# A change to a kernel

A Trainium2 kernel in Tile. Each change is traced through the code before it is run; then its result is given, and at the end why.

## The inputs

From the reference program:

~~~python
D_MODEL = 1024
BATCH = 1
SEQ = 2048
DEPTH = 1
D_PLE = 256
D_MIX = 2 * D_MODEL
ATT_HEADS = 16
ATT_KV_HEADS = 2
ATT_HEAD_DIM = 64
ATT_WIDTH = ATT_HEADS * ATT_HEAD_DIM
ATT_KV_WIDTH = ATT_KV_HEADS * ATT_HEAD_DIM
WINDOW = 128
BLOCK = 128
ROPE_DIM = ATT_HEAD_DIM // 4
ROPE_THETA = 500000.0
GLA_WIDTH = D_MIX - ATT_WIDTH
GLA_HEADS = 4
GLA_V_DIM = GLA_WIDTH // GLA_HEADS
GLA_K_DIM = GLA_V_DIM // 2
GLA_QK_WIDTH = GLA_HEADS * GLA_K_DIM
GLA_GATE_RANK = 16
GLA_GATE_NORMALIZER = 16.0
GLA_CHUNK = 64
EPS = 1e-6
SPLITS = (ATT_WIDTH, ATT_KV_WIDTH, ATT_KV_WIDTH,
          GLA_QK_WIDTH, GLA_QK_WIDTH, GLA_WIDTH,
          GLA_GATE_RANK,
          ATT_WIDTH, GLA_WIDTH)
D_IN_PROJ = sum(SPLITS)
kernel_name = 'hymba_swa_sink_gla_ple_block'
_first_inputs = setup_inputs
_drawn_inputs = setup_inputs
def setup_inputs(seed: int = 0) -> dict:
    key = jax.random.key(seed)
    ks = jax.random.split(key, 16)
    nrm = lambda k, shape, scale: jax.random.normal(k, shape, jnp.float32) * scale
    x = nrm(ks[0], (BATCH, SEQ, D_MODEL), 1.0)
    p = nrm(ks[1], (DEPTH, BATCH, SEQ, D_PLE), 1.0)
    positions = jnp.broadcast_to(jnp.arange(SEQ, dtype=jnp.int32), (BATCH, SEQ))
    return {
        'x': x,
        'p': p,
        'positions': positions,
        'norm_mix': 1.0 + nrm(ks[2], (DEPTH, D_MODEL), 0.02),
        'w_in': nrm(ks[3], (DEPTH, D_MODEL, D_IN_PROJ), D_MODEL ** -0.5),
        'attn_sinks': nrm(ks[4], (DEPTH, ATT_HEADS), 0.5),
        'w_gate_up': nrm(ks[5], (DEPTH, GLA_GATE_RANK, GLA_QK_WIDTH), GLA_GATE_RANK ** -0.5),
        'b_gate': nrm(ks[6], (DEPTH, GLA_QK_WIDTH), 0.1),
        'gla_norm': 1.0 + nrm(ks[7], (DEPTH, GLA_V_DIM), 0.02),
        'w_out': nrm(ks[8], (DEPTH, D_MIX, D_MODEL), D_MIX ** -0.5),
        'ple_norm': 1.0 + nrm(ks[9], (DEPTH, D_MODEL), 0.02),
        'w_ple_gate': nrm(ks[10], (DEPTH, D_MODEL, D_MODEL), D_MODEL ** -0.5),
        'w_ple_proj': nrm(ks[11], (DEPTH, D_PLE, D_MODEL), D_PLE ** -0.5),
        'final_norm': 1.0 + nrm(ks[12], (D_MODEL,), 0.02),
    }
def setup_inputs(seed=0):
    import zlib
    import numpy as np
    out = dict(_first_inputs(seed))
    spreads = {}
    factors = {'norm_mix': 3.774,
     'attn_sinks': 8.0,
     'b_gate': 3.459,
     'gla_norm': 7.882,
     'ple_norm': 8.0,
     'final_norm': 2.89}
    for name, (base, spread) in spreads.items():
        noise = np.random.default_rng([zlib.crc32(name.encode()), seed]).standard_normal(out[name].shape)
        drawn = base * np.exp(spread * noise) if base else spread * noise
        out[name] = __import__('jax').numpy.asarray(drawn.astype(out[name].dtype))
    for name, factor in factors.items():
        out[name] = (out[name] * factor).astype(out[name].dtype)
    return out
def setup_inputs(seed=0):
    import zlib
    import numpy as np
    out = dict(_drawn_inputs(seed))
    spreads = {}
    factors = {'attn_sinks': 25.338,
     'gla_norm': 8.595,
     'ple_norm': 200.0,
     'final_norm': 24.174,
     'p': 3.599,
     'w_ple_gate': 5.126,
     'w_ple_proj': 3.595}
    for name, (base, spread) in spreads.items():
        noise = np.random.default_rng([zlib.crc32(name.encode()), seed]).standard_normal(out[name].shape)
        drawn = base * np.exp(spread * noise) if base else spread * noise
        out[name] = __import__('jax').numpy.asarray(drawn.astype(out[name].dtype))
    for name, factor in factors.items():
        out[name] = (out[name] * factor).astype(out[name].dtype)
    return out
~~~

## The kernel

This version passes the check below. Parts that the changes do not touch are left out, as marked.

~~~python
import math
from contextlib import ExitStack
import numpy as np
import concourse.bass as bass
import concourse.tile as tile
from concourse import mybir
from concourse.masks import make_identity
from concourse._compat import with_exitstack
F32 = mybir.dt.float32
F32R = mybir.dt.float32r
BF16 = mybir.dt.bfloat16
I32 = mybir.dt.int32
U8 = mybir.dt.uint8
AF = mybir.ActivationFunctionType
ALU = mybir.AluOpType
AX = mybir.AxisListType
P = 128
S = 2048
D = 1024
KD = D // P
NT = S // P
HT = NT // 2
HTOK = HT * P
DPLE = 256
DIN = 5392
C_AQ, C_AK, C_AV = 0, 1024, 1152
C_GQ, C_GK, C_GV = 1280, 1792, 2304
C_GL, C_ZA, C_ZG = 3328, 3344, 4368
EPS = 1e-6
NEG = -1.0e30
THETA = 500000.0
SW = 272
# ... lines 33 to 38 left out
):
    nc = tc.nc
    act, dve, pool, pe = nc.scalar, nc.vector, nc.gpsimd, nc.tensor
    PSUM = bass.MemoryType.PSUM
    dram = ctx.enter_context(tc.tile_pool(name="dram", bufs=1, space=bass.MemoryType.DRAM))
    yts = [dram.tile([P, 16, P], F32, name=f"yts{t}") for t in range(NT)]
    hs = [dram.tile([P, D], F32, name=f"hs{t}") for t in range(NT)]
    cp = ctx.enter_context(tc.tile_pool(name="cp", bufs=1))
    psum = ctx.enter_context(tc.tile_pool(name="psum", bufs=2, space=PSUM))
    def pt(tag, shape=(P, 512), dtype=F32, bufs=2):
        return psum.tile(list(shape), dtype, name=tag, tag=tag, bufs=bufs)
    identr = cp.tile([P, P], F32R, name="identr")
    ident = identr.bitcast(F32)
    with tc.tile_pool(name="idp", bufs=1) as idp:
        ident0 = idp.tile([P, P], F32, name="ident0")
        make_identity(nc, ident0)
        dve.tensor_copy(identr, ident0)
    def split(h, l, src, eng=None):
        act.activation(h, src, AF.Copy)
        (eng or dve).tensor_tensor(l, src, h, op=ALU.subtract)
    def rms_scale(ss, n):
        r = small.tile([P, 1], F32, name="rms", tag="rms", bufs=4)
        pool.tensor_scalar(r, ss, 1.0 / n, EPS, op0=ALU.mult, op1=ALU.add)
        pool.tensor_tensor(r, r, mhalf, op=ALU.pow)
        return r
    small = ctx.enter_context(tc.tile_pool(name="small", bufs=2))
    mhalf = cp.tile([P, 1], F32, name="mhalf")
    dve.memset(mhalf, -0.5)
    def gemm(ps, lhs_h, lhs_l, rhs_h, rhs_l, nk):
        for k in range(nk):
            pe.matmul(ps, lhs_h(k), rhs_h(k), start=(k == 0), stop=False)
            pe.matmul(ps, lhs_h(k), rhs_l(k), start=False, stop=False)
            pe.matmul(ps, lhs_l(k), rhs_h(k), start=False, stop=(k == nk - 1))
    with ExitStack() as p1:
        kvp = p1.enter_context(tc.tile_pool(name="kvp", bufs=1))
        rawp = p1.enter_context(tc.tile_pool(name="rawp", bufs=3))
        wps = [p1.enter_context(tc.tile_pool(name=f"wp{i}", bufs=1)) for i in range(2)]
        up = p1.enter_context(tc.tile_pool(name="up", bufs=1))
        c1 = p1.enter_context(tc.tile_pool(name="c1", bufs=1))
        wk = p1.enter_context(tc.tile_pool(name="wk", bufs=1))
        uth = up.tile([P, KD, HTOK], F32R, name="uth")
        utl = up.tile([P, KD, HTOK], F32R, name="utl")
        kT = kvp.tile([P, 2, 2, (HT + 1) * P], F32R, name="kT")
        vs = kvp.tile([P, HT + 1, 2, 2, 64], F32R, name="vs")
        vd = kvp.tile([P, HT, 2, 2, 64], F32R, name="vd")
        gT = c1.tile([P, HTOK], F32R, name="gT")
        st = c1.tile([P, 4, 256], F32, name="st")
        dall = c1.tile([P, 4, NT, 2], F32, name="dall")
# ... lines 87 to 89 left out
        def w2(name, dtype=F32, shape=(P, 512)):
            return wk.tile(list(shape), dtype, name=name, tag="w2", bufs=6)
        def w4(name, dtype=F32, shape=(P, 1024)):
            return wk.tile(list(shape), dtype, name=name, tag="w4", bufs=4)
        def w1(name, dtype=F32, shape=(P, 256)):
            return wk.tile(list(shape), dtype, name=name, tag="w1", bufs=8)
        pmask = c1.tile([P, P], F32, name="pmask")
        umask = c1.tile([P, P], U8, name="umask")
        negc = c1.tile([P, 1], F32, name="negc")
        reset = c1.tile([P, 8, 64], F32, name="reset")
        sk = c1.tile([P, 16], F32, name="sk")
        nsk = c1.tile([P, 16], F32, name="nsk")
        bg = c1.tile([P, 4], F32, name="bg")
        gn = c1.tile([P, 256], F32, name="gn")
        wup = c1.tile([P, 512], F32R, name="wup")
        csC = c1.tile([P, NT, 16], F32, name="csC")
        csS = c1.tile([P, NT, 16], F32, name="csS")
        def constants():
# ... lines 108 to 136 left out
            pos_i = wk.tile([16, P], I32, name="pos_i", tag="w1", bufs=8)
            nc.scalar.dma_start(pos_i, pos.rearrange("(t p) -> t p", p=P))
            pos_f = wk.tile([16, P], F32, name="pos_f", tag="w1", bufs=8)
# ... lines 140 to 142 left out
            post = wk.tile([P, 16], F32, name="post", tag="w1", bufs=8)
            dve.tensor_copy(post, pp[:, 0:16])
            NF = 8
            ra_t = kvp.tile([P, 16, NT, NF], F32, name="ra_t", tag="pq", bufs=1)
            ki = w2("ki", I32, (P, NT, NF))
            if True:
# ... lines 149 to 169 left out
                PI = float(np.nextafter(np.float32(math.pi), np.float32(0)))
# ... lines 171 to 179 left out
        def rope(q, nh, t):
            cb = csC[:, t, :].unsqueeze(1).broadcast_to([P, nh, 16])
            s0 = csS[:, t, 0:8].unsqueeze(1).broadcast_to([P, nh, 8])
            s1 = csS[:, t, 8:16].unsqueeze(1).broadcast_to([P, nh, 8])
            a = wk.tile([P, 4, 16], F32, name="ra", tag="ra", bufs=2)[:, 0:nh, :]
            b = wk.tile([P, 4, 16], F32, name="rb", tag="rb", bufs=2)[:, 0:nh, :]
            dve.tensor_tensor(a, q[:, :, 0:16], cb, op=ALU.mult)
            dve.tensor_tensor(b[:, :, 0:8], q[:, :, 8:16], s0, op=ALU.mult)
            dve.tensor_tensor(b[:, :, 8:16], q[:, :, 0:8], s1, op=ALU.mult)
            dve.tensor_tensor(q[:, :, 0:16], a, b, op=ALU.add)
        w_v = w_in.rearrange("(k p) c -> p k c", p=P)
        slot = [0]
        def load_w(cols, fast=False):
# ... lines 193 to 195 left out
            wh = wp.tile([P, KD, SW], F32R, name="wh", tag="wh")
            wl = wp.tile([P, KD, SW], F32R, name="wl", tag="wl")
            for k0 in range(0, KD, 2):
                raw = rawp.tile([P, 2, SW], F32, name="raw", tag="raw")
# ... lines 200 to 207 left out
        def tok_gemm(ps, w, lt, c0, n):
            ts_ = slice(lt * P, lt * P + P)
            gemm(ps[:, 0:n], lambda k: uth[:, k, ts_], lambda k: utl[:, k, ts_],
                 lambda k: w[0][:, k, c0:c0 + n], lambda k: w[1][:, k, c0:c0 + n], KD)
        def tr_gemm(ps, w, c0, q):
            ts_ = slice(q * 512, q * 512 + 512)
            gemm(ps, lambda k: w[0][:, k, c0:c0 + P], lambda k: w[1][:, k, c0:c0 + P],
                 lambda k: uth[:, k, ts_], lambda k: utl[:, k, ts_], KD)
        chains = []
        def tick():
            for c in list(chains):
                if next(c, True):
                    chains.remove(c)
        def spawn(c):
            chains.append(c)
        nm = c1.tile([P, D], F32, name="nm")
        xts = {}
        def u_norm(half, lt):
            t = half * HT + lt
            xt = w4("xt")
            nc.sync.dma_start(xt, x[t * P:(t + 1) * P, :])
            junk = w2("junk", BF16, (P, 1024))
            ss = small.tile([P, 1], F32, name="ss", tag="ss", bufs=4)
            act.activation(junk, xt, AF.Square, accum_out=ss)
            rs = rms_scale(ss, D)
            xts[t] = (xt, rs)
        def u_scale(half, lt):
            xt, rs = xts[half * HT + lt]
            dve.scalar_tensor_tensor(xt, xt, rs, nm, op0=ALU.mult, op1=ALU.mult)
        def u_tr(half, lt):
            xt, _ = xts.pop(half * HT + lt)
            for g in range(2):
                tp = pt("t")
                for j in range(4):
                    pe.transpose(tp[:, j * P:(j + 1) * P], xt[:, (4 * g + j) * P:(4 * g + j + 1) * P], ident)
                split(uth[:, 4 * g:4 * g + 4, lt * P:(lt + 1) * P],
                      utl[:, 4 * g:4 * g + 4, lt * P:(lt + 1) * P],
                      tp.rearrange("p (k n) -> p k n", k=4))
        vraw_prev = [None]
        def carry_kv():
            act.activation(kT[:, :, :, 0:P], kT[:, :, :, HT * P:(HT + 1) * P], AF.Copy)
            act.activation(vs[:, 0], vs[:, HT], AF.Copy)
        def section_a(half, lt, w):
# ... lines 251 to 255 left out
            vr = wk.tile([P, 2, 64], F32, name="vr", tag="vr", bufs=2)
            dve.tensor_copy(vr, ps[:, 128:256].rearrange("p (h d) -> p h d", h=2))
            gl = wk.tile([P, 16], F32, name="gl", tag="gl", bufs=2)
# ... lines 259 to 288 left out
            dve.tensor_copy(gT[:, lt * P:(lt + 1) * P], tp2[:, 0:P])
        def za_block(wz, szas, sub, ct):
            if ct == 0:
                szas[sub] = w4("sza", shape=(P, 2, 512))
            sza = szas[sub]
            ps = pt("acc")
            tr_gemm(ps, wz, ct * P, sub)
            act.activation(sza[:, ct, :], ps, AF.Tanh, scale=0.5)
            dve.scalar_tensor_tensor(sza[:, ct, :], sza[:, ct, :], 1.0, ps, op0=ALU.add, op1=ALU.mult)
        def att_tile(half, g, wq, lt, szas):
# ... lines 299 to 309 left out
            for j in range(4):
                pe.transpose(tp[:, j * P:(j + 1) * P], stk[:, j].rearrange("p a d -> p (a d)"), identr)
            qT = w2("qT", F32R, (P, 4, P))
            act.activation(qT, tp.rearrange("p (h n) -> p h n", h=4), AF.Copy)
            yield
            sp = pt("s", (P, 4, 256), bufs=1)
            win = slice(lt * P, lt * P + 256)
            for j in range(4):
                pe.matmul(sp[:, j, :], qT[:, j, :], kT[:, kv, 0, win], start=True, stop=False)
                pe.matmul(sp[:, j, :], qT[:, j, :], kT[:, kv, 1, win], start=False, stop=True)
            s = w2("s", F32, (P, 4, P))
            act.activation(s, sp[:, :, P:256], AF.Copy)
            um = umask.unsqueeze(1).broadcast_to([P, 4, P])
            if t == 0:
                dve.copy_predicated(s, um, negc.unsqueeze(2).broadcast_to([P, 4, P]))
            else:
                dve.copy_predicated(s, um, sp[:, :, 0:P])
            hsl = slice(4 * g, 4 * g + 4)
            sm = wk.tile([P, 6, 4], F32, name="sm", tag="sm", bufs=3)
            mx, ng, es, su, dn = (sm[:, i, :] for i in range(5))
            dve.tensor_reduce(out=mx, in_=s, op=ALU.max, axis=AX.X)
            dve.scalar_tensor_tensor(ng, mx, -1.0, nsk[:, hsl], op0=ALU.mult, op1=ALU.min)
            dve.tensor_tensor(es, ng, nsk[:, hsl], op=ALU.subtract)
            act.activation(es, es, AF.Exp)
            for j in range(4):
                act.activation(s[:, j, :], s[:, j, :], AF.Exp, bias=ng[:, j:j + 1], accum_out=su[:, j:j + 1])
            dve.tensor_tensor(dn, su, es, op=ALU.add)
            dve.reciprocal(dn, dn)
            dve.scalar_tensor_tensor(s, s, 0.5, dn.unsqueeze(2).broadcast_to([P, 4, P]),
                                     op0=ALU.mult, op1=ALU.mult)
            yield
            yield
            tp = pt("t")
            for j in range(4):
                pe.transpose(tp[:, j * P:(j + 1) * P], s[:, j, :], ident)
            pq = kvp.tile([P, 4, 512], F32R, name="pq", tag="pq", bufs=1)
            split(pq[:, 0, :], pq[:, 1, :], tp)
            pmb = pmask.unsqueeze(1).broadcast_to([P, 4, P])
            for i in range(2):
                pool.tensor_tensor(pq[:, 2 + i, :].rearrange("p (h n) -> p h n", h=4),
                                   pq[:, i, :].rearrange("p (h n) -> p h n", h=4), pmb, op=ALU.mult)
            yield
            yield
            po = pt("o")
            vp = vs[:, lt, kv].rearrange("p a d -> p (a d)")
            vq = vd[:, lt, kv].rearrange("p a d -> p (a d)")
            pe.matmul(po, vp, pq[:, 0, :], start=True, stop=False)
            pe.matmul(po, vp, pq[:, 1, :], start=False, stop=False)
            pe.matmul(po, vq, pq[:, 2, :], start=False, stop=False)
            pe.matmul(po, vq, pq[:, 3, :], start=False, stop=True)
            pv = po.rearrange("p (a b n) -> p a b n", a=2, b=2)
            ot = w1("ot", shape=(P, 2, P))
            act.activation(ot[0:64], pv[64:128, :, 0, :], AF.Copy)
            act.activation(ot[64:128], pv[0:64, :, 1, :], AF.Copy)
            dve.tensor_tensor(ot[0:64], ot[0:64], pv[0:64, :, 0, :], op=ALU.add)
            dve.tensor_tensor(ot[64:128], ot[64:128], pv[64:128, :, 1, :], op=ALU.add)
            oy = w1("oy", shape=(P, 2, P))
            l2 = lt % 4
            dve.tensor_tensor(oy, ot, szas[lt // 4][:, :, l2 * P:(l2 + 1) * P], op=ALU.mult)
            nc.sync.dma_start(yts[t][:, 2 * g:2 * g + 2, :], oy)
        def gla_gates(half, h, sub, res):
            ps = pt("acc")
            pe.matmul(ps, wup[:, h * P:(h + 1) * P], gT[:, sub * 512:sub * 512 + 512], start=True, stop=True)
            e = w2("e")
            act.activation(e, ps, AF.Abs, bias=bg[:, h:h + 1])
            b = w2("b")
            dve.tensor_scalar(b, ps, bg[:, h:h + 1], 0.0, op0=ALU.add, op1=ALU.min)
            act.activation(e, e, AF.Exp, scale=-1.0)
            act.activation(e, e, AF.Ln, bias=1.0)
            dve.tensor_tensor(e, b, e, op=ALU.subtract)
            dve.tensor_tensor_scan(b, reset.rearrange("p a n -> p (a n)"), e, 0.0, ALU.mult, ALU.add)
            bv = b.rearrange("p (c two n) -> p c two n", two=2, n=64)
            t0 = half * HT + sub * 4
            act.activation(dall[:, h, t0:t0 + 4, :], bv[:, :, :, 63], AF.Exp, scale=1.0 / 16)
            la = wk.tile([P, 4], F32, name="la", tag="la", bufs=2)
            dve.tensor_copy(la, bv[:, :, 0, 63])
            dve.tensor_tensor(bv[:, :, 0, :], bv[:, :, 0, :], la.unsqueeze(2).broadcast_to([P, 4, 64]),
                              op=ALU.subtract)
            ep, em = e, w2("em")
            act.activation(ep, b, AF.Exp, scale=1.0 / 16)
            act.activation(em, b, AF.Exp, scale=-1.0 / 16)
            res[sub] = (ep, em)
        def qk_block(wqk, qks, gates, sub, j):
            if j == 0:
                qks[sub] = w4("qk", shape=(P, 2, 512))
            qk = qks[sub]
            ps = pt("acc")
            tr_gemm(ps, wqk, j * P, sub)
            if j == 0:
                dve.scalar_tensor_tensor(qk[:, 0, :], ps, 128.0 ** -0.5, gates[sub][0], op0=ALU.mult, op1=ALU.mult)
            else:
                dve.tensor_tensor(qk[:, 1, :], ps, gates[sub][1], op=ALU.mult)
        def v_block(wv, vt, lt):
            if lt % 4 == 0:
                vt[lt // 4] = w4("v", shape=(P, 4, 256))
            ps = pt("acc")
            tok_gemm(ps, wv, lt, 0, 256)
            act.activation(vt[lt // 4][:, lt % 4, :], ps[:, 0:256], AF.Copy)
        def gla_tile(half, h, wz, lt, qks, vt):
            t = half * HT + lt
# ... lines 410 to 412 left out
            v = vt[lt // 4][:, l2, :]
            tp = pt("t")
            pe.matmul(tp[:, 0:P], ki, qd, start=True, stop=True)
            pe.transpose(tp[:, P:256], ki, ident)
            ak = w1("ak", shape=(P, 2, P))
            at, kt = ak[:, 0, :], ak[:, 1, :]
            dve.tensor_tensor(at, tp[:, 0:P], pmask, op=ALU.mult)
            act.activation(kt, tp[:, P:256], AF.Copy)
            sd = w1("sd")
            if t > 0:
                dve.tensor_scalar(sd, st[:, h, :], dall[:, h, t - 1, 1:2], dall[:, h, t, 0:1],
                                  op0=ALU.mult, op1=ALU.mult)
            ps = pt("acc")
            tok_gemm(ps, wz, lt, 0, 256)
            m = w1("m")
            act.activation(m, ps[:, 0:256], AF.Tanh, scale=0.5)
            dve.scalar_tensor_tensor(m, m, 1.0, ps[:, 0:256], op0=ALU.add, op1=ALU.mult)
            pool.tensor_tensor(m, m, gn, op=ALU.mult)
            pk = pt("o")
            pe.matmul(pk[:, 0:256], kt, v, start=True, stop=True)
            if t > 0:
                dve.tensor_tensor(st[:, h, :], pk[:, 0:256], sd, op=ALU.add)
            else:
                dve.tensor_copy(st[:, h, :], pk[:, 0:256])
            po = pt("o")
            if t > 0:
                pe.matmul(po[:, 0:256], qd, sd, start=True, stop=False)
            pe.matmul(po[:, 0:256], at, v, start=(t == 0), stop=True)
            y = w1("y")
            ss = small.tile([P, 1], F32, name="ss", tag="ss", bufs=4)
            act.activation(y, po[:, 0:256], AF.Square, accum_out=ss)
            rs = rms_scale(ss, 256)
            dve.scalar_tensor_tensor(y, po[:, 0:256], rs, m, op0=ALU.mult, op1=ALU.mult)
            yield
            tq = pt("t")
            for j in range(2):
                pe.transpose(tq[:, j * P:(j + 1) * P], y[:, j * P:(j + 1) * P], ident)
            oy = w1("oyg", shape=(P, 2, P))
            act.activation(oy, tq[:, 0:256].rearrange("p (a n) -> p a n", a=2), AF.Copy)
            nc.sync.dma_start(yts[t][:, 8 + 2 * h:10 + 2 * h, :], oy)
        def run_chain(c):
            next(c)
            tick()
            spawn(c)
        A_COLS = [(C_AK, 128), (C_AV, 128), (C_GL, 16)]
        LAG = 2
        u_norm(0, 0)
        nc.sync.dma_start(nm, norm_mix.partition_broadcast(P))
        u_scale(0, 0)
        wA = load_w(A_COLS, True)
        u_norm(0, 1)
        u_scale(0, 1)
        u_tr(0, 0)
        for half in range(2):
# ... lines 467 to 470 left out
            for s_ in range(HT + LAG):
# ... lines 472 to 476 left out
                if s_ < HT:
                    a = section_a(half, s_, wA)
                    next(a)
                    if half == 0 and s_ == 0:
                        constants()
                    tick()
# ... lines 483 to 488 left out
            for i in range(4):
# ... lines 490 to 494 left out
                for kind, j in (("z", 0), ("q", 0), ("q", 1), ("z", 1), ("q", 2), ("q", 3),
                                ("q", 4), ("z", 2), ("q", 5), ("q", 6), ("z", 3), ("q", 7)):
                    if kind == "z":
                        za_block(wz, szas, j // 2, j % 2)
                        tick()
                        if i == 0 and j == 3:
                            gla_gates(half, i, 0, gates)
                    else:
                        run_chain(att_tile(half, i, wq, j, szas))
                if i > 0:
# ... lines 505 to 513 left out
                wz = load_w([(C_ZG + 256 * i, 256)])
                for sub in range(2):
                    for j in range(2):
                        qk_block(wqk, qks, gates, sub, j)
                        tick()
                    for l2 in range(4):
                        lt = sub * 4 + l2
                        if lt == 1:
                            gla_gates(half, i, 1, gates)
                        run_chain(gla_tile(half, i, wz, lt, qks, vt))
                        if half == 0 and i == 3:
                            if lt == 3:
                                wA = load_w(A_COLS)
# ... lines 527 to 533 left out
    with ExitStack() as p2:
        tpa = p2.enter_context(tc.tile_pool(name="tpa", bufs=1, reuse_waits="tile"))
        fs = p2.enter_context(tc.tile_pool(name="fs", bufs=1, reuse_waits="tile"))
        xpa = p2.enter_context(tc.tile_pool(name="xpa", bufs=1, reuse_waits="tile"))
        tpb = p2.enter_context(tc.tile_pool(name="tpb", bufs=1, reuse_waits="tile"))
        xpb = p2.enter_context(tc.tile_pool(name="xpb", bufs=1, reuse_waits="tile"))
        fp = p2.enter_context(tc.tile_pool(name="fp", bufs=1, reuse_waits="tile"))
        NS = [slice(0, 512), slice(512, 1024)]
        hp = [dram.tile([P, D], F32, name=f"hp{t}") for t in range(NT)]
        def x4(name, shape=(P, D), dtype=F32, first=False):
            if first:
                return xpa.tile(list(shape), dtype, name=name, tag="x4a", bufs=5)
            return xpb.tile(list(shape), dtype, name=name, tag="x4", bufs=12)
        def f2(name, shape=(P, 512), dtype=F32):
            return fp.tile(list(shape), dtype, name=name, tag="f2", bufs=8)
        def sub(eng, o, i0, i1):
            eng.tensor_tensor(o, i0, i1, op=ALU.subtract)
        def add(eng, o, i0, i1):
            eng.tensor_tensor(o, i0, i1, op=ALU.add)
        pn = small.tile([P, KD], F32, name="pn", tag="pn", bufs=1)
        with nc.allow_non_contiguous_dma(reason="small"):
            nc.sync.dma_start(pn, ple_norm.rearrange("(k p) -> p k", p=P))
        def t_prep(src, scale=None):
            T = []
            for k in range(4):
                first = k == 0
                raw = []
                for kk in (k, k + 4):
                    r = x4("raw2", first=True)
                    nc.sync.dma_start(r, src[kk * P:(kk + 1) * P, :])
                    if scale is not None:
                        act.activation(r, r, AF.Copy, scale=scale[:, kk:kk + 1])
                    raw.append(r)
                r0, r1 = raw
                pool_ = tpa if first else tpb
                th, tl = [pool_.tile([P, 7, 512], F32R, name=f"t{c}", tag="T", bufs=2 if first else 6) for c in "hl"]
                t1, t2, t3, t4 = (f2(f"t{i}") for i in range(4))
                sub(dve, t1, r0[:, NS[1]], r0[:, NS[0]])
                sub(dve, t2, r1[:, NS[1]], t1)
                sub(dve, t3, r1[:, NS[1]], r0[:, NS[1]])
                sub(dve, t4, r1[:, NS[0]], t2)
                for i, m, eng in ((0, r0[:, NS[0]], dve), (5, t2, pool), (6, t3, dve), (4, t1, pool),
                                    (1, r1[:, NS[0]], dve), (2, r1[:, NS[1]], pool), (3, t4, dve)):
                    split(th[:, i], tl[:, i], m, eng)
                T.append((th, tl))
            return T
        def combos(ya, yb):
            a11, a12, a21, a22 = ya[:, 0:4], ya[:, 4:8], yb[:, 0:4], yb[:, 4:8]
            C = [None] * 7
            def operand(i, src, eng):
                C[i] = x4(f"c{i}", (P, 2, 4, P), F32R)
                split(C[i][:, 0], C[i][:, 1], src, eng)
            s = fs.tile([P, 4, P], F32, name="s", tag="fs")
            operand(0, a11, dve)
            add(dve, s, a21, a22)
            sub(pool, a21, a11, a21)
            operand(4, s, dve)
            sub(dve, s, s, a11)
            operand(5, s, dve)
            operand(6, a21, pool)
            sub(dve, s, a12, s)
            operand(1, a12, pool)
            operand(2, s, dve)
            operand(3, a22, pool)
            return C
        def prod(ps, C, T, i, k):
            th, tl = T[k]
            pe.matmul(ps, C[i][:, 0, k, :], th[:, i, :], start=(k == 0), stop=False)
            pe.matmul(ps, C[i][:, 0, k, :], tl[:, i, :], start=False, stop=False)
            pe.matmul(ps, C[i][:, 1, k, :], th[:, i, :], start=False, stop=(k == 3))
        def products(C, T, q, wide, fresh):
            q11, q12, q21, q22 = q
            order = (0, 5, 6, 4, 1, 2, 3)
            if wide:
                sw = psum.tile([P, 2, 512], F32, name="sw", tag="s", bufs=1)
                bank = [pt("acc"), pt("acc"), pt("o"), pt("o"), sw[:, 0], sw[:, 1], pt("t")]
                bank = dict(zip(order, bank))
                for k in range(4):
                    for i in order:
                        prod(bank[i], C, T, i, k)
                def get(i):
                    return bank[i]
            else:
                def get(i):
                    ps = pt(("acc", "o")[order.index(i) % 2])
                    for k in range(4):
                        prod(ps, C, T, i, k)
                    return ps
            if fresh:
                act.activation(q11, get(0), AF.Copy)
                add(dve, q12, q11, get(5))
                add(dve, q21, q12, get(6))
                ps = get(4)
                add(dve, q22, q21, ps)
                add(dve, q12, q12, ps)
                add(dve, q11, q11, get(1))
                add(dve, q12, q12, get(2))
                add(dve, q21, q21, get(3))
                return
            p1, u, v = f2("p1"), f2("u"), f2("v")
            act.activation(p1, get(0), AF.Copy)
            add(pool, q11, q11, p1)
            add(dve, u, p1, get(5))
            add(pool, q12, q12, u)
            add(dve, v, u, get(6))
            add(pool, q22, q22, v)
            add(pool, q21, q21, v)
            ps = get(4)
            add(dve, q12, q12, ps)
            add(dve, q22, q22, ps)
            add(dve, q11, q11, get(1))
            add(dve, q12, q12, get(2))
            add(dve, q21, q21, get(3))
        def load_y(ps_, t):
            ys = []
            for i in range(2):
                y = x4("y", (P, KD, P), first=(ps_ == 0 and t == 0))
                nc.sync.dma_start(y, yts[t + i][:, KD * ps_:KD * ps_ + KD, :])
                ys.append(y)
            C = combos(*ys)
            xs = []
            for i in range(2):
                xt = x4("xt2")
                nc.sync.dma_start(xt, hp[t + i] if ps_ else x[(t + i) * P:(t + i + 1) * P, :])
                xs.append(xt)
            return C, xs
        def out_pair(ps_, t, C, xs, T, wide):
            q = [xs[0][:, NS[0]], xs[0][:, NS[1]], xs[1][:, NS[0]], xs[1][:, NS[1]]]
            products(C, T, q, wide, False)
            for i in range(2):
                nc.sync.dma_start((hs if ps_ else hp)[t + i], xs[i])
        def load_h(t):
            hts, ys, rss = [], [], []
            for i in range(2):
                ht = x4("ht")
                nc.sync.dma_start(ht, hs[t + i])
                y = x4("hT", (P, KD, P))
                for g in range(2):
                    tp = pt("t")
                    for j in range(4):
                        pe.transpose(tp[:, j * P:(j + 1) * P], ht[:, (4 * g + j) * P:(4 * g + j + 1) * P], ident)
                    act.activation(y[:, 4 * g:4 * g + 4, :], tp.rearrange("p (k n) -> p k n", k=4), AF.Copy)
                junk = f2("junk3", (P, D), BF16)
                ss = small.tile([P, 1], F32, name="ssh", tag="ssh", bufs=6)
                act.activation(junk, ht, AF.Square, accum_out=ss)
                rss.append(rms_scale(ss, D))
                hts.append(ht)
                ys.append(y)
            return combos(*ys), hts, rss, [load_p(t + i) for i in range(2)]
        def load_p(t):
            pi = fs.tile([P, DPLE], F32, name="pi", tag="pi", bufs=2)
            nc.sync.dma_start(pi, p_in[t * P:(t + 1) * P, :])
            pT = fs.tile([P, 2, 2, P], F32R, name="pT", tag="pT", bufs=3)
            tp = pt("t")
            for j in range(2):
                pe.transpose(tp[:, j * P:(j + 1) * P], pi[:, j * P:(j + 1) * P], ident)
            split(pT[:, 0], pT[:, 1], tp[:, 0:256].rearrange("p (k n) -> p k n", k=2))
            return pT
        def proj(pT, pp=None):
            if pp is None:
                pp = psum.tile([P, 2, 512], F32, name="pp", tag="s", bufs=1)
                pp = [pp[:, 0], pp[:, 1]]
            for ps, ns in zip(pp, NS):
                for k in range(2):
                    pe.matmul(ps, pT[:, 0, k, :], wq_[k][0][:, ns], start=(k == 0), stop=False)
                    pe.matmul(ps, pT[:, 0, k, :], wq_[k][1][:, ns], start=False, stop=False)
                    pe.matmul(ps, pT[:, 1, k, :], wq_[k][0][:, ns], start=False, stop=(k == 1))
            return pp
        def gate_pair(t, C, hts, rss, pTs, T, wide, fn):
            q = [f2(f"q{i}") for i in range(4)]
            last = t + 2 == NT
            if last:
                pps = [proj(pTs[0]), proj(pTs[1], [pt("t"), pt("t")])]
            products(C, T, q, wide, True)
            if not last:
                pps = [proj(pTs[i]) for i in range(2)]
            for i in range(2):
                pp = pps[i]
                s2 = small.tile([P, 2], F32, name="s2", tag="s2", bufs=4)
                junk = f2("junk4", (P, D), BF16)
                for n, ns in enumerate(NS):
                    o = q[2 * i + n]
                    act.activation(o, o, AF.Sigmoid, scale=rss[i])
                    dve.tensor_tensor(o, o, pp[n], op=ALU.mult)
                    add(dve if last else pool, o, o, hts[i][:, ns])
                    act.activation(junk[:, ns], o, AF.Square, accum_out=s2[:, n:n + 1])
                ss2 = small.tile([P, 1], F32, name="ss2", tag="ss2", bufs=4)
                add(dve, ss2, s2[:, 0:1], s2[:, 1:2])
                rs2 = rms_scale(ss2, D)
                for n, ns in enumerate(NS):
                    o = q[2 * i + n]
                    dve.scalar_tensor_tensor(o, o, rs2, fn[:, ns], op0=ALU.mult, op1=ALU.mult)
                    nc.sync.dma_start(out[(t + i) * P:(t + i + 1) * P, ns], o)
        NP = NT // 2
        T = t_prep(w_out[0:D, :])
        cur = load_y(0, 0)
        for ps_ in range(2):
            for pr in range(NP):
                if pr < NP - 1:
                    nxt = load_y(ps_, 2 * pr + 2)
                elif ps_ == 0:
                    Tn = t_prep(w_out[D:2 * D, :])
                    nxt = load_y(1, 0)
                else:
                    Tn = t_prep(w_ple_gate, pn)
                    nxt = load_h(0)
                out_pair(ps_, 2 * pr, *cur, T, pr in (0, NP - 1))
                cur = nxt
            T = Tn
        fn = x4("fn", first=True)
        nc.sync.dma_start(fn, final_norm.partition_broadcast(P))
        wq_ = []
        for k in range(2):
            raw = x4("raw3")
            nc.sync.dma_start(raw, w_ple_proj[k * P:(k + 1) * P, :])
            hl = [x4(f"wp{c}", dtype=F32R, first=True) for c in "hl"]
            split(hl[0], hl[1], raw, dve)
            wq_.append(hl)
        for pr in range(NP):
            if pr < NP - 1:
                nxt = load_h(2 * pr + 2)
            gate_pair(2 * pr, *cur, T, pr == 0, fn)
            cur = nxt
_INS = ["x", "p", "positions", "norm_mix", "w_in", "attn_sinks", "w_gate_up", "b_gate", "gla_norm",
        "w_out", "ple_norm", "w_ple_gate", "w_ple_proj", "final_norm"]
def kernel(**inputs):
    import concourse.bacc as _bacc
    import concourse.tile as _tile
    from concourse import mybir as _mybir
    from concourse.bass_utils import run_bass_kernel_spmd as _run
    shapes = {"x": (S, D), "p": (S, DPLE), "positions": (S,), "norm_mix": (D,), "w_in": (D, DIN),
              "attn_sinks": (16,), "w_gate_up": (16, 512), "b_gate": (512,), "gla_norm": (256,),
              "w_out": (2 * D, D), "ple_norm": (D,), "w_ple_gate": (D, D), "w_ple_proj": (DPLE, D),
              "final_norm": (D,)}
    nc = _bacc.Bacc("TRN2", target_bir_lowering=False, num_devices=1)
    arrays, args = {}, []
    for name in _INS:
        a = np.ascontiguousarray(inputs[name]).reshape(shapes[name])
        arrays[f"in_{name}"] = a
        args.append(nc.dram_tensor(f"in_{name}", a.shape, _mybir.dt.from_np(a.dtype), kind="ExternalInput").ap())
    args.append(nc.dram_tensor("out_0", (S, D), _mybir.dt.float32, kind="ExternalOutput").ap())
    with _tile.TileContext(nc, schedule_with_timeline_sim=True) as tc:
        hybrid_block_kernel(tc, *args)
    r = _run(nc, [arrays], core_ids=[0])
    return np.asarray(r.results[0]["out_0"]).reshape(1, S, D)
~~~

## The check

Each version is built for the chip and then run in the instruction-level simulator with its race detector on. The run must end, and the outputs must be finite and agree with the reference within bounds. A version can fail by a data race, a semaphore race, a deadlock, NaN or inf, wrong values, a read of memory that it has not written, or a refusal by the build. The simulator fills memory that was never written with NaN and refuses most reads of bytes that still belong to an earlier tile. Tile gives a tile its slot at its first write; tiles of one tag take their slots in the order in which the code first writes them, while other ready work may be reordered; a deadlock over slots is found when the kernel is built.

## Change 1, to the kernel above

~~~diff
--- before.py
+++ after.py
@@ -540,10 +540,10 @@
         fp = p2.enter_context(tc.tile_pool(name="fp", bufs=1, reuse_waits="tile"))
         NS = [slice(0, 512), slice(512, 1024)]
         hp = [dram.tile([P, D], F32, name=f"hp{t}") for t in range(NT)]
-        def x4(name, shape=(P, D), dtype=F32, first=False):
-            if first:
-                return xpa.tile(list(shape), dtype, name=name, tag="x4a", bufs=5)
-            return xpb.tile(list(shape), dtype, name=name, tag="x4", bufs=12)
+        def x4(name, shape=(P, D), dtype=F32):
+            return xpa.tile(list(shape), dtype, name=name, tag="x4", bufs=5)
+        def x2(name, shape=(P, 4, P), dtype=F32):
+            return xpb.tile(list(shape), dtype, name=name, tag="x2", bufs=24)
         def f2(name, shape=(P, 512), dtype=F32):
             return fp.tile(list(shape), dtype, name=name, tag="f2", bufs=8)
         def sub(eng, o, i0, i1):
@@ -553,37 +553,35 @@
         pn = small.tile([P, KD], F32, name="pn", tag="pn", bufs=1)
         with nc.allow_non_contiguous_dma(reason="small"):
             nc.sync.dma_start(pn, ple_norm.rearrange("(k p) -> p k", p=P))
-        def t_prep(src, scale=None):
-            T = []
-            for k in range(4):
-                first = k == 0
-                raw = []
-                for kk in (k, k + 4):
-                    r = x4("raw2", first=True)
-                    nc.sync.dma_start(r, src[kk * P:(kk + 1) * P, :])
-                    if scale is not None:
-                        act.activation(r, r, AF.Copy, scale=scale[:, kk:kk + 1])
-                    raw.append(r)
-                r0, r1 = raw
-                pool_ = tpa if first else tpb
-                th, tl = [pool_.tile([P, 7, 512], F32R, name=f"t{c}", tag="T", bufs=2 if first else 6) for c in "hl"]
-                t1, t2, t3, t4 = (f2(f"t{i}") for i in range(4))
-                sub(dve, t1, r0[:, NS[1]], r0[:, NS[0]])
-                sub(dve, t2, r1[:, NS[1]], t1)
-                sub(dve, t3, r1[:, NS[1]], r0[:, NS[1]])
-                sub(dve, t4, r1[:, NS[0]], t2)
-                for i, m, eng in ((0, r0[:, NS[0]], dve), (5, t2, pool), (6, t3, dve), (4, t1, pool),
-                                    (1, r1[:, NS[0]], dve), (2, r1[:, NS[1]], pool), (3, t4, dve)):
-                    split(th[:, i], tl[:, i], m, eng)
-                T.append((th, tl))
-            return T
-        def combos(ya, yb):
-            a11, a12, a21, a22 = ya[:, 0:4], ya[:, 4:8], yb[:, 0:4], yb[:, 4:8]
+        def t_prep(src, k):
+            first = k == 0
+            raw = []
+            for kk in (k, k + 4):
+                r = x4("raw2")
+                nc.sync.dma_start(r, src[kk * P:(kk + 1) * P, :])
+                raw.append(r)
+            r0, r1 = raw
+            pool_ = tpa if first else tpb
+            th, tl = [pool_.tile([P, 7, 512], F32R, name=f"t{c}", tag="T", bufs=2 if first else 6) for c in "hl"]
+            tm = x4("tm", (P, 2, 512))
+            sub(dve, tm[:, 0], r0[:, NS[1]], r0[:, NS[0]])
+            split(th[:, 0], tl[:, 0], r0[:, NS[0]], dve)
+            split(th[:, 4], tl[:, 4], tm[:, 0], pool)
+            sub(dve, tm[:, 1], r1[:, NS[1]], tm[:, 0])
+            split(th[:, 5], tl[:, 5], tm[:, 1], dve)
+            split(th[:, 1:3], tl[:, 1:3], r1.rearrange("p (a n) -> p a n", a=2), pool)
+            sub(dve, tm[:, 0], r1[:, NS[0]], tm[:, 1])
+            split(th[:, 3], tl[:, 3], tm[:, 0], pool)
+            sub(dve, tm[:, 1], r1[:, NS[1]], r0[:, NS[1]])
+            split(th[:, 6], tl[:, 6], tm[:, 1], dve)
+            return th, tl
+        def combos(A, g):
+            a11, a12, a21, a22 = [a[:, 2 * g:2 * g + 2, :] for a in A]
             C = [None] * 7
             def operand(i, src, eng):
-                C[i] = x4(f"c{i}", (P, 2, 4, P), F32R)
+                C[i] = x2(f"c{i}", (P, 2, 2, P), F32R)
                 split(C[i][:, 0], C[i][:, 1], src, eng)
-            s = fs.tile([P, 4, P], F32, name="s", tag="fs")
+            s = fs.tile([P, 2, P], F32, name="s", tag="fs", bufs=2)
             operand(0, a11, dve)
             add(dve, s, a21, a22)
             sub(pool, a21, a11, a21)
@@ -598,9 +596,11 @@
             return C
         def prod(ps, C, T, i, k):
             th, tl = T[k]
-            pe.matmul(ps, C[i][:, 0, k, :], th[:, i, :], start=(k == 0), stop=False)
-            pe.matmul(ps, C[i][:, 0, k, :], tl[:, i, :], start=False, stop=False)
-            pe.matmul(ps, C[i][:, 1, k, :], th[:, i, :], start=False, stop=(k == 3))
+            c = C[k // 2][i]
+            j = k % 2
+            pe.matmul(ps, c[:, 0, j, :], th[:, i, :], start=(k == 0), stop=False)
+            pe.matmul(ps, c[:, 0, j, :], tl[:, i, :], start=False, stop=False)
+            pe.matmul(ps, c[:, 1, j, :], th[:, i, :], start=False, stop=(k == 3))
         def products(C, T, q, wide, fresh):
             q11, q12, q21, q22 = q
             order = (0, 5, 6, 4, 1, 2, 3)
@@ -645,41 +645,49 @@
             add(dve, q12, q12, get(2))
             add(dve, q21, q21, get(3))
         def load_y(ps_, t):
-            ys = []
+            A = []
             for i in range(2):
-                y = x4("y", (P, KD, P), first=(ps_ == 0 and t == 0))
-                nc.sync.dma_start(y, yts[t + i][:, KD * ps_:KD * ps_ + KD, :])
-                ys.append(y)
-            C = combos(*ys)
-            xs = []
+                for j in range(2):
+                    y = x2("y")
+                    nc.sync.dma_start(y, yts[t + i][:, KD * ps_ + 4 * j:KD * ps_ + 4 * j + 4, :])
+                    A.append(y)
+            return A
+        def load_x(ps_, t):
+            q = []
             for i in range(2):
-                xt = x4("xt2")
-                nc.sync.dma_start(xt, hp[t + i] if ps_ else x[(t + i) * P:(t + i + 1) * P, :])
-                xs.append(xt)
-            return C, xs
-        def out_pair(ps_, t, C, xs, T, wide):
-            q = [xs[0][:, NS[0]], xs[0][:, NS[1]], xs[1][:, NS[0]], xs[1][:, NS[1]]]
+                for ns in NS:
+                    xt = x2("xt2", (P, 512))
+                    nc.sync.dma_start(xt, hp[t + i][:, ns] if ps_ else x[(t + i) * P:(t + i + 1) * P, ns])
+                    q.append(xt)
+            return q
+        def out_pair(ps_, t, C, q, T, wide):
             products(C, T, q, wide, False)
             for i in range(2):
-                nc.sync.dma_start((hs if ps_ else hp)[t + i], xs[i])
+                for n in range(2):
+                    nc.sync.dma_start((hs if ps_ else hp)[t + i][:, NS[n]], q[2 * i + n])
         def load_h(t):
-            hts, ys, rss = [], [], []
+            hts, A = [], []
             for i in range(2):
-                ht = x4("ht")
-                nc.sync.dma_start(ht, hs[t + i])
-                y = x4("hT", (P, KD, P))
-                for g in range(2):
+                ht = [x2("ht", (P, 512)) for _ in NS]
+                hn = [f2("hn") for _ in NS]
+                ss = small.tile([P, 2], F32, name="ssh", tag="ssh", bufs=4)
+                for n in range(2):
+                    nc.sync.dma_start(ht[n], hs[t + i][:, NS[n]])
+                    act.activation(hn[n], ht[n], AF.Square, accum_out=ss[:, n:n + 1])
+                s1 = small.tile([P, 1], F32, name="ss1", tag="ss1", bufs=4)
+                add(pool, s1, ss[:, 0:1], ss[:, 1:2])
+                rs = rms_scale(s1, D)
+                for n in range(2):
+                    dve.tensor_scalar(hn[n], ht[n], rs, None, op0=ALU.mult)
+                    y = x2("hT")
                     tp = pt("t")
                     for j in range(4):
-                        pe.transpose(tp[:, j * P:(j + 1) * P], ht[:, (4 * g + j) * P:(4 * g + j + 1) * P], ident)
-                    act.activation(y[:, 4 * g:4 * g + 4, :], tp.rearrange("p (k n) -> p k n", k=4), AF.Copy)
-                junk = f2("junk3", (P, D), BF16)
-                ss = small.tile([P, 1], F32, name="ssh", tag="ssh", bufs=6)
-                act.activation(junk, ht, AF.Square, accum_out=ss)
-                rss.append(rms_scale(ss, D))
-                hts.append(ht)
-                ys.append(y)
-            return combos(*ys), hts, rss, [load_p(t + i) for i in range(2)]
+                        pe.transpose(tp[:, j * P:(j + 1) * P], hn[n][:, j * P:(j + 1) * P], ident)
+                    dve.tensor_tensor(y, tp.rearrange("p (k n) -> p k n", k=4),
+                                      pn[:, 4 * n:4 * n + 4].unsqueeze(2).broadcast_to([P, 4, P]), op=ALU.mult)
+                    A.append(y)
+                hts += ht
+            return A, hts, [load_p(t + i) for i in range(2)]
         def load_p(t):
             pi = fs.tile([P, DPLE], F32, name="pi", tag="pi", bufs=2)
             nc.sync.dma_start(pi, p_in[t * P:(t + 1) * P, :])
@@ -699,7 +707,7 @@
                     pe.matmul(ps, pT[:, 0, k, :], wq_[k][1][:, ns], start=False, stop=False)
                     pe.matmul(ps, pT[:, 1, k, :], wq_[k][0][:, ns], start=False, stop=(k == 1))
             return pp
-        def gate_pair(t, C, hts, rss, pTs, T, wide, fn):
+        def gate_pair(t, C, hts, pTs, T, wide, fn):
             q = [f2(f"q{i}") for i in range(4)]
             last = t + 2 == NT
             if last:
@@ -710,13 +718,12 @@
             for i in range(2):
                 pp = pps[i]
                 s2 = small.tile([P, 2], F32, name="s2", tag="s2", bufs=4)
-                junk = f2("junk4", (P, D), BF16)
-                for n, ns in enumerate(NS):
+                for n in range(2):
                     o = q[2 * i + n]
-                    act.activation(o, o, AF.Sigmoid, scale=rss[i])
+                    act.activation(o, o, AF.Sigmoid)
                     dve.tensor_tensor(o, o, pp[n], op=ALU.mult)
-                    add(dve if last else pool, o, o, hts[i][:, ns])
-                    act.activation(junk[:, ns], o, AF.Square, accum_out=s2[:, n:n + 1])
+                    add(dve if last else pool, o, o, hts[2 * i + n])
+                    act.activation(pp[n], o, AF.Square, accum_out=s2[:, n:n + 1])
                 ss2 = small.tile([P, 1], F32, name="ss2", tag="ss2", bufs=4)
                 add(dve, ss2, s2[:, 0:1], s2[:, 1:2])
                 rs2 = rms_scale(ss2, D)
@@ -725,35 +732,51 @@
                     dve.scalar_tensor_tensor(o, o, rs2, fn[:, ns], op0=ALU.mult, op1=ALU.mult)
                     nc.sync.dma_start(out[(t + i) * P:(t + i + 1) * P, ns], o)
         NP = NT // 2
-        T = t_prep(w_out[0:D, :])
-        cur = load_y(0, 0)
+        srcs = [w_out[0:D, :], w_out[D:2 * D, :], w_ple_gate]
+        T = [t_prep(srcs[0], k) for k in range(2)]
+        A = load_y(0, 0)
+        C = [combos(A, 0)]
+        T.append(t_prep(srcs[0], 2))
+        C.append(combos(A, 1))
+        T.append(t_prep(srcs[0], 3))
+        rest = [load_x(0, 0)]
         for ps_ in range(2):
             for pr in range(NP):
                 if pr < NP - 1:
-                    nxt = load_y(ps_, 2 * pr + 2)
-                elif ps_ == 0:
-                    Tn = t_prep(w_out[D:2 * D, :])
-                    nxt = load_y(1, 0)
+                    A = load_y(ps_, 2 * pr + 2)
+                    Cn = [combos(A, 0), combos(A, 1)]
+                    rn = [load_x(ps_, 2 * pr + 2)]
                 else:
-                    Tn = t_prep(w_ple_gate, pn)
-                    nxt = load_h(0)
-                out_pair(ps_, 2 * pr, *cur, T, pr in (0, NP - 1))
-                cur = nxt
+                    if ps_ == 0:
+                        A, rn = load_y(1, 0), None
+                    else:
+                        A, *rn = load_h(0)
+                    Tn = [t_prep(srcs[ps_ + 1], k) for k in range(2)]
+                    Cn = [combos(A, 0)]
+                    Tn.append(t_prep(srcs[ps_ + 1], 2))
+                    Cn.append(combos(A, 1))
+                    Tn.append(t_prep(srcs[ps_ + 1], 3))
+                    if rn is None:
+                        rn = [load_x(1, 0)]
+                out_pair(ps_, 2 * pr, C, *rest, T, pr in (0, NP - 1))
+                C, rest = Cn, rn
             T = Tn
-        fn = x4("fn", first=True)
+        fn = x4("fn")
         nc.sync.dma_start(fn, final_norm.partition_broadcast(P))
         wq_ = []
         for k in range(2):
-            raw = x4("raw3")
-            nc.sync.dma_start(raw, w_ple_proj[k * P:(k + 1) * P, :])
-            hl = [x4(f"wp{c}", dtype=F32R, first=True) for c in "hl"]
-            split(hl[0], hl[1], raw, dve)
+            hl = [x4(f"wp{c}", dtype=F32R) for c in "hl"]
+            for ns in NS:
+                raw = x2("raw3", (P, 512))
+                nc.sync.dma_start(raw, w_ple_proj[k * P:(k + 1) * P, ns])
+                split(hl[0][:, ns], hl[1][:, ns], raw, dve)
             wq_.append(hl)
         for pr in range(NP):
             if pr < NP - 1:
-                nxt = load_h(2 * pr + 2)
-            gate_pair(2 * pr, *cur, T, pr == 0, fn)
-            cur = nxt
+                A, *rn = load_h(2 * pr + 2)
+                Cn = [combos(A, 0), combos(A, 1)]
+            gate_pair(2 * pr, C, *rest, T, pr == 0, fn)
+            C, rest = Cn, rn
 _INS = ["x", "p", "positions", "norm_mix", "w_in", "attn_sinks", "w_gate_up", "b_gate", "gla_norm",
         "w_out", "ple_norm", "w_ple_gate", "w_ple_proj", "final_norm"]
 def kernel(**inputs):
~~~

### Trace

1. Hunks in order.
- `x4` becomes one tag "x4" in `xpa`, 5 slots of 4 KiB. The new `x2` is tag "x2" in `xpb`, 24 slots of 2 KiB.
- `t_prep(src, k)` does one k, uses `tm` from x4 instead of four `f2` tiles, and drops `scale`.
- `combos(A, g)` builds half the k range. C tiles become (P,2,2,P) and `s` halves with 2 slots.
- `prod` indexes `C[k // 2][i]` and `j = k % 2`.
- `load_y`, `load_x` and `out_pair` work on half-row tiles.
- `load_h` normalises in `hn`, multiplies by `pn` after the transpose, and calls `load_p` before the combos.
- `gate_pair` drops `rss`; the junk of Square goes to `pp[n]` in PSUM.
- The driver interleaves `t_prep` and `combos`; `raw3` is in x2, while `fn` and the `wp` tiles are in x4.

2. Space. Before, per partition: tpa 2×14336 = 28672; tpb 6×14336 = 86016; xpa 20480; xpb 12×4096 = 49152; fp 16384; fs 2048 + 2×1024 + 3×2048 = 10240. The sum is 210944 B. After: xpb 24×2048 = 49152, and `s` 2×1024 = 2048, so the sum is equal. In `small`, `ssh` goes from 6 to 4 slots and `ss1` adds 4, so two more slots. With 32 B per slot: cp 512+32, rms 128, ss 128, pn 32, ssh 128, ss1 128, s2 128, ss2 128 give 1344, for a total of 212288. The Trainium skill (SBUF) gives about 208 KiB usable. About 500 B remain.

3. Is `t_prep` the same algebra? `tm[:, 0]` = r0b−r0a goes to index 4. `tm[:, 1]` = r1b−tm0 goes to 5. `r1` as (a n) fills 1 and 2 with r1a and r1b. `tm[:, 0]` = r1a−tm1 goes to 3, and `tm[:, 1]` = r1b−r0b goes to 6. These are the old t1, t2, t4, t3 at the old indices. The second write of `tm[:, 0]` follows the index-4 split's reads in code, and Tile tracks that write-after-read. GpSimd operands are all SBUF.

4. Do `combos` and `prod` agree? `load_y` appends (i=0,j=0), (0,1), (1,0), (1,1), which are a11, a12, a21, a22. Group g takes k = 2g, 2g+1. For k=0: C[0], j 0; k=1: C[0], j 1; k=3: C[1], j 1. Start is at k=0 and stop at k=3. The in-place `sub(pool, a21, a11, a21)` touches only slice g, so group 1 still sees raw data.

5. Call shapes. `rest = [load_x(0, 0)]` unpacks to `out_pair(ps_, t, C, q, T, wide)`. `A, *rn = load_h(0)` gives rn = [hts, pTs], which fits `gate_pair(t, C, hts, pTs, T, wide, fn)`. `hts` is flat, so `hts[2 * i + n]` is tile i, half n. At ps_=0, pr=7, `rn is None` brings in `load_x(1, 0)`, whose hp[0] was written by `out_pair(0, 0)` in both halves. `load_h(0)` reads hs[0] and hs[1], stored at ps_=1, pr=0.

6. Can x2 deadlock in the middle pairs? The current pair holds 14 C + 4 xt = 18. The next takes 4 y (22) and 2 C (24), and the third C waits. `out_pair` of the current pair needs no x2 slot, only acc/o banks and p1, u, v. Its products free C tiles, so the rest follows. One pair's own total is 4+14+4 = 22, which fits 24.

7. Can `load_h` with x2 and f2 form a cycle? The order in x2 is ht,ht,y,y,ht,ht,y,y. With 18 held, six fit: both ht pairs and the first two y. So all four `hn` can get their first writes, and the last two y wait for C releases. In f2, 4 `hn` precede 4 `q` (or p1,u,v), which is 8 slots at most, so the current pair's products still get theirs. Those products release C and the y proceed.

8. Is PSUM tag "t" a cycle in the wide case? For `gate_pair(0)` the second tile's two transposes may hold both t banks while their y wait for x2. The wide products assign `pt("t")` to i=3 only. The other six products own acc, acc, o, o, sw and can run all four k, since ready work may pass a blocked first write. They free 12 C tiles, the two y get slots and the t banks clear. Next `load_p(3)` needs a fourth pT with 3 slots: its `tp` holds one t bank, the other goes to i=3, products end, `proj(pTs[0])` frees a pT. The s tag runs sw, then pp, in code order. No cycle closes.

9. Same question at `load_h(0)` before `out_pair(1, 14)`, wide. pT is unoccupied there, f2 needs 4 hn + 3, and the six products again free C. `Tn[0]` waits for T[0] to be released by k=0 of all seven products, i=3 included; i=3 waits only for t banks, which depend on `load_h(0)` and not on `Tn`.

10. x4 slots. Each k uses raw2, raw2, tm. k=0 takes 3, k=1 takes 2, and k=1's tm waits for k=0's splits, which wait at most for T release. After the last k, `fn` and four `wp` tiles fill exactly 5 and stay. No later line takes x4. The four `raw3` in x2 sit beside 18 held tiles, 22 of 24, and are freed by their splits.

11. Squares into PSUM: `act.activation(pp[n], o, AF.Square, accum_out=...)`. The Trainium skill (PSUM) lets ScalarE write 4-byte dtypes to PSUM; pp is F32. The preceding read of `pp[n]` by DVE is ordered by Tile, and a later proj into the slot starts with `start=(k == 0)`, so the junk is overwritten. Holding pp until Square needs only `hts` and q, already present.

12. Operands in `load_h`. `dve.tensor_tensor(y, tp..., pn broadcast)` has one PSUM input and one SBUF input. `hn[n]` is first written by Square, then rewritten as ht×rs before the transpose. `ss` has both columns written before `add(pool, s1, ...)`. Every new read has a writer.

13. Values. The old gate was sigmoid(rs·(h @ (pn·W))); the new is sigmoid((h·rs·pn) @ W). The `pn[:, 4 * n:4 * n + 4]` columns match k = 4n..4n+3, and the partition is the feature within k after the transpose. `ple_norm` is about 1600 with 2 % spread, so scaling the other operand leaves relative split and Strassen error about the same, and rows are now equal in size. Residual uses raw `ht`, never overwritten.

14. Weighing: no fault was found. The riskiest new access is the second tile's y in `load_h` waiting on x2 while both t banks are held ahead of wide products; the six banks outside tag "t" in `bank = [pt("acc"), pt("acc"), pt("o"), ...` close it. Remaining doubts are the tight space and scheduler behaviour around slots. The forecast is a pass.

Verdict before the run: it passes the check (chance of passing: 84 in 100).

### Result

The version passed the check.

## Why change 1 passed

A near version deadlocked:

~~~text
DeadlockException: Deadlock detected!
Tile wpl_18705 (needed by I-18707, InstTensorTensor from kernel.py::58) is waiting for a slot of tag 'x4' of pool 'xpa' (bufs=5); all of that tag's slots are held by fn_18694, raw3_18702, wph_18698, wph_18704, wpl_18699.
Tile pT_18778 (needed by I-18782, InstActivation from kernel.py::57) is waiting for a slot of tag 'pT' (without tag= or offset=, a tile's tag is its name) of pool 'fs' (bufs=3); all of that tag's slots are held by pT_18427, pT_18435, pT_18770.
[cut]
~~~

From that version to this one:

~~~diff
--- before.py
+++ after.py
@@ -766,8 +766,9 @@
         wq_ = []
         for k in range(2):
-            raw = x4("raw3")
-            nc.sync.dma_start(raw, w_ple_proj[k * P:(k + 1) * P, :])
             hl = [x4(f"wp{c}", dtype=F32R) for c in "hl"]
-            split(hl[0], hl[1], raw, dve)
+            for ns in NS:
+                raw = x2("raw3", (P, 512))
+                nc.sync.dma_start(raw, w_ple_proj[k * P:(k + 1) * P, ns])
+                split(hl[0][:, ns], hl[1][:, ns], raw, dve)
             wq_.append(hl)
         for pr in range(NP):
~~~

The tightest place is tag "x4" once every `x4` call draws on the 5 slots of `xpa`. `fn` and the four tiles of `hl = [x4(f"wp{c}", dtype=F32R) for c in "hl"]` stay live through the gate phase: 1 + 4 = 5, with none to spare. What keeps it right is `raw = x2("raw3", (P, 512))`, which puts the staging tiles in the other pool. There 14 C tiles and 4 `ht` tiles may be held, so four `raw3` make at most 22 of 24.

The near version staged with `x4("raw3")`. Its first `raw3` could be released, but at k=1 the five holders were exactly those in the message: `fn_18694`, `wph_18698`, `wpl_18699`, `raw3_18702`, `wph_18704`. `wpl_18705`, needed by I-18707, was a sixth. I-18707 is likely the subtraction in `split`, which also reads `raw3_18702`, so the slot waited for an instruction that itself needed the slot. The pT line likely follows from it: `proj` needs `wq_[1]`, so older pT tiles are not released.

In the earlier passing kernel `raw3` came from `xpb` (12 slots), apart from the five in `xpa`.

The deciding rule comes from the message and the code: a tile that stays live holds its slot, and a tag cannot hold more live tiles than its `bufs`.

The trace in hindsight. Step 10 decided it for the place the near version broke: `fn` and four `wp` tiles "fill exactly 5 and stay", with `raw3` in x2 at "22 of 24". Both counts hold on recount, as do the 212288 B of the printed tiles and the slot counts of steps 6 to 9. Step 14 ranked the x2 and "t" wait above the tag with no free slot, though step 10 had already closed the latter. The pass settles the doubts about space and about slot order under the builder's scheduler. The space total covers printed tiles only, so tiles in left-out lines were outside it. Behaviour on a chip was not run.

To carry over. When two pools are regrouped by tile size, count for each tag the tiles that live to the end plus the staging tiles needed to fill the last of them, and compare that sum with `bufs`.
